# A change to a kernel

A Trainium2 kernel in Tile. Each change is traced through the code before it is run; then its result is given, and at the end why.

## The inputs

From the reference program:

~~~python
D_MODEL = 2048
BATCH = 1
SEQ = 256
DEPTH = 1
N_MEM = 256
BRANCH_W = 1024
N_BRANCH = 3
CHUNK = 128
SG_GROUPS = 8
SG_GROUP_W = BRANCH_W // SG_GROUPS
SSM_GROUP_W = 16
SSM_GROUPS = BRANCH_W // SSM_GROUP_W
SSM_STATE = 64
XA_HEADS = 4
XA_HEAD_DIM = BRANCH_W // XA_HEADS
N_IN = 7 * BRANCH_W + N_BRANCH * D_MODEL
EPS = 1e-6
DT_MIN = 1e-3
DT_MAX = 1e-1
EIG_CLIP = 1e-4
kernel_name = 'hybrid_sg_s5_memxattn_trunk'
_drawn_inputs = setup_inputs
def setup_inputs(seed: int = 0) -> dict:
    key = jax.random.key(seed)
    ks = jax.random.split(key, 26)
    f32 = jnp.float32
    def nrm(k, shape, scale):
        return jax.random.normal(k, shape, f32) * scale
    L, D, W = DEPTH, D_MODEL, BRANCH_W
    G, H, P = SSM_GROUPS, SSM_GROUP_W, SSM_STATE
    x = nrm(ks[0], (BATCH, SEQ, D), 1.0)
    mem = nrm(ks[1], (BATCH, N_MEM, D), 1.0)
    pre_norm_g = 1.0 + nrm(ks[2], (L, D), 0.05)
    post_norm_g = 1.0 + nrm(ks[3], (L, D), 0.05)
    mem_norm_g = 1.0 + nrm(ks[4], (L, D), 0.05)
    w_in = nrm(ks[5], (L, D, N_IN), D ** -0.5)
    sg_ln_g = 1.0 + nrm(ks[6], (L, W), 0.05)
    sg_ln_b = nrm(ks[7], (L, W), 0.01)
    sg_w = nrm(ks[8], (L, SG_GROUPS, CHUNK, CHUNK), 0.5 * CHUNK ** -0.5)
    sg_b = 1.0 + nrm(ks[9], (L, SG_GROUPS, CHUNK), 0.1)
    ssm_a_re = -0.5 + nrm(ks[10], (L, G, P), 0.01)
    ssm_a_im = jnp.broadcast_to(math.pi * jnp.arange(P, dtype=f32), (L, G, P))
    ssm_log_dt = jax.random.uniform(ks[11], (L, G), f32, math.log(DT_MIN), math.log(DT_MAX))
    ssm_b_re = nrm(ks[12], (L, G, P, H), (2 * H) ** -0.5)
    ssm_b_im = nrm(ks[13], (L, G, P, H), (2 * H) ** -0.5)
    ssm_c_re = nrm(ks[14], (L, G, H, P), P ** -0.5)
    ssm_c_im = nrm(ks[15], (L, G, H, P), P ** -0.5)
    ssm_d = nrm(ks[16], (L, G, H), 0.5)
    glu_w = nrm(ks[17], (L, W, W), W ** -0.5)
    glu_b = nrm(ks[18], (L, W), 0.01)
    xa_wk = nrm(ks[19], (L, D, W), D ** -0.5)
    xa_wv = nrm(ks[20], (L, D, W), D ** -0.5)
    w_branch = nrm(ks[21], (L, N_BRANCH, W, D), W ** -0.5)
    w_out = nrm(ks[22], (L, D, D), D ** -0.5)
    return {'x': x, 'mem': mem, 'pre_norm_g': pre_norm_g, 'post_norm_g': post_norm_g,
            'mem_norm_g': mem_norm_g, 'w_in': w_in, 'sg_ln_g': sg_ln_g, 'sg_ln_b': sg_ln_b,
            'sg_w': sg_w, 'sg_b': sg_b, 'ssm_a_re': ssm_a_re, 'ssm_a_im': ssm_a_im,
            'ssm_log_dt': ssm_log_dt, 'ssm_b_re': ssm_b_re, 'ssm_b_im': ssm_b_im,
            'ssm_c_re': ssm_c_re, 'ssm_c_im': ssm_c_im, 'ssm_d': ssm_d, 'glu_w': glu_w,
            'glu_b': glu_b, 'xa_wk': xa_wk, 'xa_wv': xa_wv, 'w_branch': w_branch, 'w_out': w_out}
def setup_inputs(seed=0):
    import zlib
    import numpy as np
    out = dict(_drawn_inputs(seed))
    spreads = {}
    factors = {'mem_norm_g': 8.0,
     'sg_ln_g': 29.974,
     'sg_ln_b': 200.0,
     'ssm_a_re': 64.0,
     'ssm_a_im': 30.184,
     'ssm_log_dt': 30.504,
     'ssm_b_re': 41.464,
     'ssm_b_im': 41.36,
     'ssm_c_re': 41.208,
     'ssm_c_im': 41.704,
     'glu_w': 26.779,
     'glu_b': 200.0,
     'sg_b': 5.263,
     'ssm_d': 3.41}
    for name, (base, spread) in spreads.items():
        noise = np.random.default_rng([zlib.crc32(name.encode()), seed]).standard_normal(out[name].shape)
        drawn = base * np.exp(spread * noise) if base else spread * noise
        out[name] = __import__('jax').numpy.asarray(drawn.astype(out[name].dtype))
    for name, factor in factors.items():
        out[name] = (out[name] * factor).astype(out[name].dtype)
    return out
~~~

## The kernel

This version passes the check below.

~~~python
import math
from contextlib import ExitStack
import concourse.bass as bass
import concourse.tile as tile
from concourse import mybir
from concourse.masks import make_identity
from concourse._compat import with_exitstack
F32 = mybir.dt.float32
F32R = mybir.dt.float32r
I32 = mybir.dt.int32
BF16 = mybir.dt.bfloat16
AF = mybir.ActivationFunctionType
ALU = mybir.AluOpType
AX = mybir.AxisListType
PSUM = bass.MemoryType.PSUM
P = 128
D = 2048
T = 256
W = 1024
NQ = 32
EPS = 1e-6
EIG_CLIP = 1e-4
LOG2E = 1.4426950408889634
LN2_HI = 0.693359375
LN2_LO = -2.12194440054690583e-4
INV2PI = 1.0 / (2.0 * math.pi)
PI2_1 = 6.28125
PI2_2 = 0.0019340515136718750
PI2_3 = 2.0 * math.pi - PI2_1 - PI2_2
RND = 12582912.0
AHEAD = 250
BEHIND = 0
NWARM = 8
VPAD = 112
CM_OFF = 352 // 4
RT = (0.7, 1.0, 0.5, 0.8, 0.4, 0.9, 1.45)
GELU_S = 2.0 * math.sqrt(2.0 / math.pi)
GELU_C = 0.044715
@with_exitstack
def trunk(ctx: ExitStack, tc: tile.TileContext, I, out):
    nc = tc.nc
    v, a, g, pe = nc.vector, nc.scalar, nc.gpsimd, nc.tensor
    xp = ctx.enter_context(tc.tile_pool(name="xp", bufs=1))
    xp.tile([P, 96], F32, name="xpad")
    const = ctx.enter_context(tc.tile_pool(name="const", bufs=1))
    big = ctx.enter_context(tc.tile_pool(name="big", bufs=1))
    rawp = ctx.enter_context(tc.tile_pool(name="rawp", bufs=3))
    hip = ctx.enter_context(tc.tile_pool(name="hip", bufs=3))
    wk = ctx.enter_context(tc.tile_pool(name="wk", bufs=2))
    s5p = ctx.enter_context(tc.tile_pool(name="s5p", bufs=2))
    s5c = ctx.enter_context(tc.tile_pool(name="s5c", bufs=1))
    accp = ctx.enter_context(tc.tile_pool(name="accp", bufs=2, space=PSUM))
    bup = ctx.enter_context(tc.tile_pool(name="bup", bufs=2, space=PSUM))
    yp = ctx.enter_context(tc.tile_pool(name="yp", bufs=1, space=PSUM))
    miscp = ctx.enter_context(tc.tile_pool(name="miscp", bufs=1, space=PSUM))
    ctx.enter_context(tc.manual_schedule(engines={mybir.EngineType.PE}))
    n_ = [0]
    def nm(s):
        n_[0] += 1
        return f"{s}_{n_[0]}"
    def slot(tag, shape, dt=F32):
        return big.tile(shape, dt, tag=tag, name=nm(tag))
    def small(shape, dt=F32):
        s = nm("sm")
        return const.tile(shape, dt, tag=s, name=s)
    def load(src):
        t = rawp.tile([P, 2048], F32, tag="raw", name=nm("raw"))
        nc.sync.dma_start(out=t, in_=src)
        return t
    def halves(off):
        t = hip.tile([P, 2 * 1024 + 128], F32R, tag="hl", name=nm("hl"))
        return t[:, off:off + 1024], t[:, off + 1024:off + 2048]
    def split(src, off=0):
        hi, lo = halves(off)
        with tc.high_priority(offset=AHEAD):
            split_to(hi, lo, src)
        return hi, lo
    def split_to(hi, lo, src):
        a.copy(out=hi, in_=src)
        v.tensor_tensor(out=lo, in0=src, in1=hi.bitcast(F32), op=ALU.subtract)
    def rsqrt(src, n):
        y = small([P, n])
        t = small([P, n])
        h = small([P, n])
        v.tensor_scalar(out=y.bitcast(I32), in0=src.bitcast(I32), scalar1=1, scalar2=None,
                        op0=ALU.arith_shift_right)
        v.tensor_scalar(out=y.bitcast(I32), in0=y.bitcast(I32), scalar1=-1.0, scalar2=float(0x5F3759DF),
                        op0=ALU.mult, op1=ALU.add)
        v.tensor_scalar(out=h, in0=src, scalar1=-0.5, scalar2=None, op0=ALU.mult)
        for _ in range(3):
            v.tensor_tensor(out=t, in0=y, in1=y, op=ALU.mult)
            v.tensor_tensor(out=t, in0=t, in1=h, op=ALU.mult)
            v.scalar_tensor_tensor(out=y, in0=t, scalar=1.5, in1=y, op0=ALU.add, op1=ALU.mult)
        return y
    def acc_tile():
        return accp.tile([P, 2, 512], F32, tag="acc", name=nm("acc"))
    warm = const.tile([P, 1], F32, name="warm")
    g.memset(warm, 0.0)
    a.activation(out=warm, in_=warm, func=AF.Sigmoid)
    vecs = const.tile([P, 48 + VPAD], F32, name="vecs")[:, 0:48]
    nc.scalar.dma_start(out=vecs, in_=I["vecs"])
    g_pre, g_mem, d_s5, glu_b = vecs[:, 0:16], vecs[:, 16:32], vecs[:, 32:40], vecs[:, 40:48]
    def norm_split(src, gv, dst, k0):
        for k in range(len(dst)):
            kk = k0 + k
            r = src[:, k * T:(k + 1) * T]
            a.activation(out=dst[k][:, 0], in_=r, func=AF.Copy, scale=gv[:, kk:kk + 1])
            v.scalar_tensor_tensor(out=dst[k][:, 1], in0=r, scalar=gv[:, kk:kk + 1],
                                   in1=dst[k][:, 0].bitcast(F32), op0=ALU.mult, op1=ALU.subtract)
    def cm_mm(ps, wh, wl, hl, first, last):
        if not first:
            pe.matmul(ps[:, 0:T], lhsT=wl, rhs=hl[:, 0], start=False, stop=False)
        pe.matmul(ps, lhsT=wh, rhs=hl.rearrange("p h t -> p (h t)"), start=first, stop=last)
        if first:
            pe.matmul(ps[:, 0:T], lhsT=wl, rhs=hl[:, 0], start=False, stop=False)
    def tm_mm(ps, wh, wl, hl, ts_, first, last):
        pe.matmul(ps, lhsT=hl[:, 0, ts_], rhs=wh, start=first, stop=False)
        pe.matmul(ps, lhsT=hl[:, 0, ts_], rhs=wl, start=False, stop=False)
        pe.matmul(ps, lhsT=hl[:, 1, ts_], rhs=wh, start=False, stop=last)
    bg = [iter(()), 0.0, []]
    def pump(credit):
        with tc.high_priority(offset=-BEHIND):
            pump_(credit)
    def pump_(credit):
        bg[1] += credit
        for gen in list(bg[2]):
            while True:
                c = next(gen, "end")
                if c == "end":
                    bg[2].remove(gen)
                    break
                if c is None:
                    break
                bg[1] -= c
        while bg[1] > 0:
            c = next(bg[0], "end")
            if c in (None, "end"):
                bg[1] = 0.0
                return
            bg[1] -= c
    rate = {"cm": 0.62, "tm": RT[6]}
    def cm_block(ps, raw, hl):
        for hf in range(2):
            wh, wl = split(raw[:, hf * 1024:(hf + 1) * 1024], CM_OFF)
            for k in range(8):
                kk = hf * 8 + k
                cm_mm(ps, wh[:, k * P:(k + 1) * P], wl[:, k * P:(k + 1) * P], hl[kk], kk == 0, kk == 15)
            pump(rate["cm"])
    def tm_quarter(acc, raw, hl, kq, nk):
        for hf in range(2):
            wh, wl = split(raw[:, hf * 1024:(hf + 1) * 1024])
            for k in range(2):
                kk = kq * 4 + hf * 2 + k
                sl = slice(k * 512, (k + 1) * 512)
                for tb in range(2):
                    tm_mm(acc[tb], wh[:, sl], wl[:, sl], hl[kk], slice(tb * P, (tb + 1) * P), kk == 0, kk == nk - 1)
            pump(rate["tm"])
    def fold(ps, bc):
        t = wk.tile([P, 2, T], F32, tag="w0", name=nm("f"))
        a.copy(out=t, in_=ps[:, :, T:2 * T])
        v.tensor_tensor(out=t, in0=ps[:, :, 0:T], in1=t, op=ALU.add)
        return t
    def cm_pairs(src, nblk, hl, evac):
        for bp in range(nblk // 2):
            ps = acc_tile()
            for b in range(2):
                cm_block(ps[:, b], load(src[2 * bp + b]), hl)
            evac(bp, ps)
    wz = wk.tile([P, 512], BF16, tag="w1", name="wz", padded_shape=[P, 1024])
    g.memset(wz, 0.0)
    wps = miscp.tile([P, 512], F32, tag="misc", name="wps")
    for _ in range(NWARM):
        pe.matmul(wps, lhsT=wz[:, 0:P], rhs=wz, start=True, stop=True)
    xhl = [xp.tile([P, 2, T], F32R, name=f"x{k}") for k in range(16)]
    u = slot("U", [P, 8, T])
    acc0 = [acc_tile(), acc_tile()]
    for pc in range(8):
        if pc < 3:
            raw = rawp.tile([P, 2, 768], F32, tag="raw", name=nm("st"), padded_shape=[P, 2, 1024])
        else:
            raw = slot(("H0", "H1", "H2", "H3", "M0")[pc - 3], [P, 2, 1024])[:, :, 0:768]
        wh, wl = (z.rearrange("p (q n) -> p q n", q=2) for z in halves(CM_OFF))
        parts = [slice(0, 1), slice(1, 2)]
        for q in parts if pc < 3 else [slice(0, 2)]:
            if pc == 0 and q.start == 0:
                nc.sync.dma_start(out=raw[:, q, 0:T], in_=I["start"][pc][:, q, 0:T])
                nc.sync.dma_start(out=raw[:, q, T:768], in_=I["start"][pc][:, q, T:768])
            else:
                nc.sync.dma_start(out=raw[:, q], in_=I["start"][pc][:, q])
        for q in parts:
            for k in range(q.start, q.stop):
                norm_split(raw[:, k, 0:T], g_pre, xhl[2 * pc + k:2 * pc + k + 1], 2 * pc + k)
            split_to(wh[:, q], wl[:, q], raw[:, q, T:768])
            for k in range(q.start, q.stop):
                for b in range(4):
                    ws = slice(b * P, (b + 1) * P)
                    kk = 2 * pc + k
                    cm_mm(acc0[b // 2][:, b % 2], wh[:, k, ws], wl[:, k, ws], xhl[kk], kk == 0, kk == 15)
    ident = const.tile([P, P], F32, name="ident")
    make_identity(nc, ident)
    sp = const.tile([P, 3, NQ], F32, name="sp")
    Cin = [s5p.tile([P, NQ, 16], F32, tag="E", name=nm("Cin")) for _ in range(2)]
    def rms_sq(src):
        ss = small([P, 2])
        r = load(src)
        for hf in range(2):
            rr = r[:, hf * 1024:(hf + 1) * 1024]
            a.activation(out=rr, in_=rr, func=AF.Square, accum_out=ss[:, hf:hf + 1])
        return ss
    nrm = {}
    def rms_row(key, sss, targets):
        ss = small([P, 2])
        for tb in range(2):
            v.tensor_tensor(out=ss[:, tb:tb + 1], in0=sss[tb][:, 0:1], in1=sss[tb][:, 1:2], op=ALU.add)
        ms = small([P, 2])
        v.tensor_scalar(out=ms, in0=ss, scalar1=1.0 / D, scalar2=EPS, op0=ALU.mult, op1=ALU.add)
        yield 0.3
        yield None
        rstd = rsqrt(ms, 2)
        yield 0.8
        yield None
        ones = wk.tile([P, P], F32, tag="w1", name=nm("ones"), padded_shape=[P, 512])
        g.memset(ones, 1.0)
        dg = wk.tile([P, T], F32, tag="w1", name=nm("dg"), padded_shape=[P, 512])
        for tb in range(2):
            v.tensor_scalar(out=dg[:, tb * P:(tb + 1) * P], in0=ident, scalar1=rstd[:, tb:tb + 1], scalar2=None,
                            op0=ALU.mult)
        yield 0.3
        yield None
        ps = miscp.tile([P, 512], F32, tag="misc", name=nm("bc"))
        for tb in range(2):
            ts_ = slice(tb * P, (tb + 1) * P)
            pe.matmul(ps[:, ts_], lhsT=ones, rhs=dg[:, ts_], start=True, stop=True)
        bc = const.tile([P, 1, T], F32, name=f"bc_{key}")
        yield None
        a.copy(out=bc[:, 0, :], in_=ps[:, 0:T])
        nrm[key] = (rstd, bc.broadcast_to([P, 2, T]))
        yield None
        for t, m in targets:
            for i in range(4):
                d = t[:, 2 * i:2 * i + 2, :]
                mul_to(d, d, nrm[key][1])
                yield 0.6
                yield None
            nrm[m] = True
    def mul_to(dst, t, bc):
        v.tensor_tensor(out=dst, in0=t, in1=bc, op=ALU.mult)
    mh = [slot(f"H{i}", [P, 4, 2, T], F32R) for i in range(4)]
    mhl = [mh[k // 4][:, k % 4] for k in range(16)]
    def mem_half(hf):
        r = slot(f"M{hf}", [P, 2048])
        nc.sync.dma_start(out=r, in_=I["memT"][:, hf])
        with tc.high_priority(offset=AHEAD):
            norm_split(r, g_mem, mhl[hf * 8:hf * 8 + 8], hf * 8)
    def fold_u(d, ps):
        a.copy(out=d, in_=ps[..., T:2 * T])
        v.tensor_tensor(out=d, in0=ps[..., 0:T], in1=d, op=ALU.add)
    b45 = [bup.tile([P, 512], F32, tag="bu", name=f"bx{i}") for i in (4, 5)]
    cm_block(b45[0], load(I["w_bx"][0]), xhl)
    for i in range(2):
        fold_u(u[:, 2 * i:2 * i + 2, :], acc0[i])
    cm_block(b45[1], load(I["w_bx"][1]), xhl)
    ps = acc_tile()
    cm_block(ps[:, 0], load(I["w_bx"][2]), xhl)
    for i in range(2):
        fold_u(u[:, 4 + i, :], b45[i])
    nc.sync.dma_start(out=sp, in_=I["s5p"])
    for i in range(2):
        nc.sync.dma_start(out=Cin[i], in_=I["s5c"][:, i])
    cm_block(ps[:, 1], load(I["w_bx"][3]), xhl)
    fold_u(u[:, 6:8, :], ps)
    cbt = s5c.tile([P, NQ, 2, 32], F32, tag="cb", name="cb")
    g.memset(cbt, 0.0)
    NB = 16
    base = s5c.tile([P, NQ, 2, NB], F32, name="ebase")
    s5r = const.tile([P, NQ], F32, name="s5r")
    pwr = const.tile([P, 8, 2, NQ], F32, name="pwr")
    def tsc(o, i, s1, s2, o0, o1=ALU.bypass):
        v.tensor_scalar(out=o, in0=i, scalar1=s1, scalar2=s2, op0=o0, op1=o1)
    def tt(o, i0, i1, op):
        v.tensor_tensor(out=o, in0=i0, in1=i1, op=op)
    def stt(o, i0, s, i1, o0, o1):
        v.scalar_tensor_tensor(out=o, in0=i0, scalar=s, in1=i1, op0=o0, op1=o1)
    def s5_tables():
        cnt = [0]
        tS = [s5p.tile([P, 16, NQ], F32, tag="s", name=nm("tS"), bufs=4) for _ in range(3)]
        def st():
            cnt[0] += 1
            return tS[(cnt[0] - 1) // 16][:, (cnt[0] - 1) % 16, :]
        def exp_parts(x):
            c = st()
            tsc(c, x, -87.0, 88.0, ALU.max, ALU.min)
            n = st()
            tsc(n, c, LOG2E, RND, ALU.mult, ALU.add)
            tsc(n, n, RND, None, ALU.subtract)
            r = st()
            stt(r, n, -LN2_HI, c, ALU.mult, ALU.add)
            stt(r, n, -LN2_LO, r, ALU.mult, ALU.add)
            pw = st()
            tsc(pw, r, 1.0 / math.factorial(9), None, ALU.mult)
            yield 0.6
            for k in range(8, 0, -1):
                stt(pw, pw, 1.0 / math.factorial(k), r, ALU.add, ALU.mult)
            s = st()
            tsc(s.bitcast(I32), n, 127.0, 8388608.0, ALU.add, ALU.mult)
            yield 0.9
            return s, pw
        ai = sp[:, 1, :]
        s, pw = yield from exp_parts(sp[:, 2, :])
        dt = st()
        stt(dt, pw, 1.0, s, ALU.add, ALU.mult)
        ar = st()
        tsc(ar, sp[:, 0, :], -EIG_CLIP, None, ALU.min)
        x = st()
        tt(x, ar, dt, ALU.mult)
        s, pw = yield from exp_parts(x)
        r = s5r
        stt(r, pw, 1.0, s, ALU.add, ALU.mult)
        em1 = st()
        tt(em1, pw, s, ALU.mult)
        stt(em1, s, -1.0, em1, ALU.add, ALU.add)
        th = st()
        tt(th, ai, dt, ALU.mult)
        n = st()
        tsc(n, th, INV2PI, RND, ALU.mult, ALU.add)
        tsc(n, n, RND, None, ALU.subtract)
        ph = st()
        stt(ph, n, -PI2_1, th, ALU.mult, ALU.add)
        stt(ph, n, -PI2_2, ph, ALU.mult, ALU.add)
        stt(ph, n, -PI2_3, ph, ALU.mult, ALU.add)
        tsc(ph, ph, 0.5, None, ALU.mult)
        yield 1.1
        z = st()
        tt(z, ph, ph, ALU.mult)
        sh = st()
        tsc(sh, z, 1.0 / math.factorial(13), None, ALU.mult)
        for k in (11, 9, 7, 5, 3):
            stt(sh, sh, (1.0 if (k // 2) % 2 == 0 else -1.0) / math.factorial(k), z, ALU.add, ALU.mult)
        stt(sh, sh, 1.0, ph, ALU.add, ALU.mult)
        yield 0.8
        ch = st()
        tsc(ch, z, -1.0 / math.factorial(14), None, ALU.mult)
        for k in (12, 10, 8, 6, 4, 2):
            stt(ch, ch, (1.0 if (k // 2) % 2 == 0 else -1.0) / math.factorial(k), z, ALU.add, ALU.mult)
        tsc(ch, ch, 1.0, None, ALU.add)
        yield 0.8
        c2 = st()
        stt(c2, sh, -2.0, sh, ALU.mult, ALU.mult)
        cs = st()
        tsc(cs, c2, 1.0, None, ALU.add)
        sn = st()
        stt(sn, sh, 2.0, ch, ALU.mult, ALU.mult)
        lre = st()
        tt(lre, em1, cs, ALU.mult)
        tt(lre, lre, c2, ALU.add)
        lim = st()
        tt(lim, r, sn, ALU.mult)
        den = st()
        t2 = st()
        tt(den, ar, ar, ALU.mult)
        tt(t2, ai, ai, ALU.mult)
        tt(den, den, t2, ALU.add)
        v.reciprocal(out=den, in_=den)
        yield 1.2
        fre = st()
        fim = st()
        tt(fre, lre, ar, ALU.mult)
        tt(t2, lim, ai, ALU.mult)
        tt(fre, fre, t2, ALU.add)
        tt(fre, fre, den, ALU.mult)
        tt(fim, lim, ar, ALU.mult)
        tt(t2, lre, ai, ALU.mult)
        tt(fim, fim, t2, ALU.subtract)
        tt(fim, fim, den, ALU.mult)
        yield 0.8
        t4 = [s5p.tile([P, NQ, 16], F32, tag="P1", name=nm("t4")) for _ in range(2)]
        q1 = [s5p.tile([P, NQ, NB], F32, tag="P2", name=nm("q1")) for _ in range(2)]
        fr = fre.unsqueeze(2).broadcast_to([P, NQ, 16])
        fi = fim.unsqueeze(2).broadcast_to([P, NQ, 16])
        for ri in range(2):
            tt(t4[0], Cin[0], fi if ri else fr, ALU.mult)
            tt(t4[1], Cin[1], fr if ri else fi, ALU.mult)
            yield 1.2
            for gl in range(2):
                hp = slice(gl * 64, gl * 64 + 64)
                hc = slice(gl * 16, gl * 16 + 16)
                if ri == 0:
                    tt(cbt[hp, :, 0, hc], t4[0][hp], t4[1][hp], ALU.subtract)
                else:
                    stt(cbt[hp, :, 1, hc], t4[0][hp], -1.0, t4[1][hp], ALU.mult, ALU.subtract)
                yield 0.6
        v.memset(base[:, :, 0, 0:1], 1.0)
        v.memset(base[:, :, 1, 0:1], 0.0)
        v.tensor_copy(out=pwr[:, 0, 0], in_=cs)
        v.tensor_copy(out=pwr[:, 0, 1], in_=sn)
        for lv in range(8):
            m = 1 << lv
            if m < NB:
                cr = pwr[:, lv, 0].unsqueeze(2).broadcast_to([P, NQ, m])
                ci = pwr[:, lv, 1].unsqueeze(2).broadcast_to([P, NQ, m])
                A, B = q1[0][:, :, 0:m], q1[1][:, :, 0:m]
                lo_, up = slice(0, m), slice(m, 2 * m)
                tt(A, base[:, :, 0, lo_], cr, ALU.mult)
                tt(B, base[:, :, 1, lo_], ci, ALU.mult)
                tt(base[:, :, 0, up], A, B, ALU.subtract)
                yield 3 * (0.06 + 0.033 * m)
                tt(A, base[:, :, 0, lo_], ci, ALU.mult)
                tt(B, base[:, :, 1, lo_], cr, ALU.mult)
                tt(base[:, :, 1, up], A, B, ALU.add)
                yield 3 * (0.06 + 0.033 * m)
            if lv < 7:
                cr, ci = pwr[:, lv, 0], pwr[:, lv, 1]
                tt(t2, ci, ci, ALU.mult)
                tt(pwr[:, lv + 1, 0], cr, cr, ALU.mult)
                tt(pwr[:, lv + 1, 0], pwr[:, lv + 1, 0], t2, ALU.subtract)
                stt(pwr[:, lv + 1, 1], cr, 2.0, ci, ALU.mult, ALU.mult)
                yield 0.4
    def s5_load(q):
        rw = s5p.tile([P, 2, P], F32, tag="rw", name=nm("sb"))
        if q < 2:
            g.tensor_copy(out=rw[:, 0, 0:1], in_=mhl[0][:, 0, 0:1].bitcast(F32))
        g.dma_start(out=rw, in_=I["s5b"][q])
        return rw
    def s5_prep(q, rw, hl):
        j = q % 4
        B4 = s5p.tile([P, 2, P], F32R, tag="B4", name=nm("B4"))
        U4 = s5p.tile([P, T], F32R, tag="U4", name=nm("U4"))
        if j == 0:
            hl = s5p.tile([P, 2, T], F32R, tag="uhl", name=nm("uhl"), bufs=1)
            split_to(hl[:, 0], hl[:, 1], u[:, q // 4, :])
            yield 0.35
        a.copy(out=B4, in_=rw)
        v.tensor_tensor(out=B4[64:P], in0=rw[64:P], in1=B4[64:P].bitcast(F32), op=ALU.subtract)
        yield 0.35
        for z in range(2):
            a.copy(out=U4[32 * z:32 * z + 32], in_=hl[32 * j:32 * j + 32, z].bitcast(F32))
        a.copy(out=U4[64:P], in_=U4[0:64].bitcast(F32))
        return B4, U4, hl
    def e_start(q):
        E = s5p.tile([P, 2, T], F32, tag="E", name=nm("E"))
        a.copy(out=E[:, :, 0:NB], in_=base[:, q])
        return E
    def e_level(E, q, lv):
        m = 1 << lv
        cr, ci = pwr[:, lv, 0, q:q + 1], pwr[:, lv, 1, q:q + 1]
        t = wk.tile([P, 2, m], F32, tag="w2", name=nm("t"), padded_shape=[P, 2, P])
        a.activation(out=t, in_=E[:, :, 0:m], func=AF.Copy, scale=ci)
        stt(E[:, 0, m:2 * m], E[:, 0, 0:m], cr, t[:, 1, :], ALU.mult, ALU.subtract)
        stt(E[:, 1, m:2 * m], E[:, 1, 0:m], cr, t[:, 0, :], ALU.mult, ALU.add)
        return 0.13 + 2 * m * 0.00104
    def bu_mm(B4, U4):
        bu = bup.tile([P, 2, T], F32, tag="bu", name=nm("bu"))
        for ri in range(2):
            pe.matmul(bu[:, ri, :], lhsT=B4[:, ri, :], rhs=U4, start=True, stop=True)
        return bu
    def s5_main():
        yield from s5_tables()
        while "u" not in nrm:
            yield None
        B4, U4, hl = yield from s5_prep(0, s5_load(0), None)
        rw = s5_load(1)
        E = e_start(0)
        for lv in range(4, 8):
            yield e_level(E, 0, lv)
        bu = bu_mm(B4, U4)
        B4, U4, hl = yield from s5_prep(1, rw, hl)
        rw = s5_load(2)
        ss = []
        pend = None
        for q in range(NQ):
            nE = e_start(q + 1) if q + 1 < NQ else None
            Er = E[:, 0:1, :].broadcast_to([P, 2, T])
            Ei = E[:, 1:2, :].broadcast_to([P, 2, T])
            p1 = s5p.tile([P, 2, T], F32, tag="P1", name=nm("p1"))
            p2 = s5p.tile([P, 2, T], F32, tag="P2", name=nm("p2"))
            if nE is not None:
                yield e_level(nE, q + 1, 4)
            tt(p1, bu, Er, ALU.mult)
            tt(p2, bu, Ei, ALU.mult)
            yield 1.2
            if nE is not None:
                yield e_level(nE, q + 1, 5)
            tt(p1[:, 0], p1[:, 0], p2[:, 1], ALU.add)
            tt(p1[:, 1], p1[:, 1], p2[:, 0], ALU.subtract)
            yield 0.7
            nbu = bu_mm(B4, U4) if q + 1 < NQ else None
            if q + 2 < NQ:
                B4, U4, hl = yield from s5_prep(q + 2, rw, hl)
                if q + 3 < NQ:
                    rw = s5_load(q + 3)
            rb = s5r[:, q:q + 1].broadcast_to([P, T])
            for ri in range(2):
                v.tensor_tensor_scan(out=p2[:, ri], data0=rb, data1=p1[:, ri], initial=0.0, op0=ALU.mult, op1=ALU.add)
            yield 1.2
            if pend is not None:
                yield from s5_gelu(*pend)
                pend = None
            if nE is not None:
                yield e_level(nE, q + 1, 6)
            tt(p1, p2, Er, ALU.mult)
            tt(p2, p2, Ei, ALU.mult)
            yield 1.2
            s = s5p.tile([P, 2, T], F32, tag="s", name=nm("s"), bufs=4)
            tt(s[:, 0], p1[:, 0], p2[:, 1], ALU.subtract)
            tt(s[:, 1], p1[:, 1], p2[:, 0], ALU.add)
            yield 0.7
            if nE is not None:
                yield e_level(nE, q + 1, 7)
            ss.append(s)
            if q % 4 == 3:
                yield None
                yield None
                cb = q // 4
                ps = yp.tile([P, T], F32, tag="y", name=nm("y"), padded_shape=[P, 512])
                for ri in range(2):
                    for j in range(4):
                        pe.matmul(ps[32 * j:32 * j + 32, :], lhsT=cbt[:, cb * 4 + j, ri, :], rhs=ss[j][:, ri, :],
                                  start=ri == 0, stop=ri == 1, tile_position=(0, 32 * j))
                pend = (cb, ps)
                ss = []
            E, bu = nE, nbu
        yield from s5_gelu(*pend)
        while "A" not in nrm:
            yield None
        yg = [slot("H2", [P, 4, 2, T], F32R), slot("H3", [P, 4, 2, T], F32R)]
        for k in range(4):
            d = yg[k // 2][:, 2 * (k % 2):2 * (k % 2) + 2]
            split_to(d[:, :, 0], d[:, :, 1], u[:, 2 * k:2 * k + 2, :])
            yield 0.7
        nrm["yg"] = [yg[k // 4][:, k % 4] for k in range(8)]
    def s5_gelu(cb, ps):
        y = u[:, cb, :]
        stt(y, y, d_s5[:, cb:cb + 1], ps, ALU.mult, ALU.add)
        t = wk.tile([P, T], F32, tag="w2", name=nm("gl"))
        a.activation(out=t, in_=y, func=AF.Square)
        yield 0.35
        tsc(t, t, GELU_C, 1.0, ALU.mult, ALU.add)
        tt(t, t, y, ALU.mult)
        a.activation(out=t, in_=t, func=AF.Sigmoid, scale=GELU_S)
        yield 0.5
        tt(y, y, t, ALU.mult)
        yield 0.35
    qT = slot("X0", [P, 8, T])
    bg[0] = s5_main()
    ssx, ssm = [], []
    def evac_q(bp, ps):
        fold_u(qT[:, 2 * bp:2 * bp + 2, :], ps)
        if bp < 2:
            mem_half(bp)
        else:
            ssx.append(rms_sq(I["x"][bp - 2]))
        if bp == 3:
            bg[2].append(rms_row("x", ssx, ((u, "u"), (qT, "q"))))
    rate["cm"] = RT[0]
    cm_pairs(I["w_xq"], 8, xhl, evac_q)
    rate["cm"] = RT[1]
    kT = slot("M0", [P, 8, T])
    vv = slot("M1", [P, 2, W])
    def evac_k(bp, ps):
        fold_u(kT[:, 2 * bp:2 * bp + 2, :], ps)
        if bp < 2:
            ssm.append(rms_sq(I["mem"][bp]))
        if bp == 3:
            bg[2].append(rms_row("m", ssm, ((kT, "k"),)))
    def tm_rows(src, hl, dst, key):
        for n in range(2):
            acc = acc_tile()
            for kq in range(4):
                tm_quarter([acc[:, 0], acc[:, 1]], load(src[n, kq]), hl, kq, 16)
            for tb in range(2):
                a.activation(out=dst[:, tb, n * 512:(n + 1) * 512], in_=acc[:, tb], func=AF.Copy,
                             scale=nrm[key][0][:, tb:tb + 1])
    cm_pairs(I["wk"], 8, mhl, evac_k)
    tm_rows(I["wv"], mhl, vv, "m")
    rstd_x, rx2 = nrm["x"]
    sx = slot("H0", [P, 8, T])
    def silu(ps, d):
        mul_to(d, fold(ps, rx2), rx2)
        t = wk.tile([P, 2, T], F32, tag="w0", name=nm("sl"))
        a.activation(out=t, in_=d, func=AF.Sigmoid)
        v.tensor_tensor(out=d, in0=d, in1=t, op=ALU.mult)
    yX = [slot("H2", [P, 4, 2, T], F32R), slot("H3", [P, 4, 2, T], F32R)]
    pT = slot("H1", [P, 4, 2, T])
    def attn(h):
        for _ in range(4 * h):
            yield None
        sc = miscp.tile([P, 2, T], F32, tag="misc", name=nm("sc"))
        for qb in range(2):
            for c in range(2):
                pe.matmul(sc[:, qb, :], lhsT=qT[:, 2 * h + c, qb * P:(qb + 1) * P], rhs=kT[:, 2 * h + c, :],
                          start=c == 0, stop=c == 1)
        yield None
        nb = small([P, 2])
        sm = small([P, 2])
        v.tensor_reduce(out=nb, in_=sc, axis=AX.X, op=ALU.max)
        v.tensor_scalar(out=nb, in0=nb, scalar1=-1.0 / 16.0, scalar2=None, op0=ALU.mult)
        p = wk.tile([P, 2, T], F32, tag="w1", name=nm("p"))
        for qb in range(2):
            a.activation(out=p[:, qb, :], in_=sc[:, qb, :], func=AF.Exp, scale=1.0 / 16.0, bias=nb[:, qb:qb + 1],
                         accum_out=sm[:, qb:qb + 1])
        yield 0.7
        yield None
        v.reciprocal(out=sm, in_=sm)
        for qb in range(2):
            v.tensor_scalar(out=p[:, qb, :], in0=p[:, qb, :], scalar1=sm[:, qb:qb + 1], scalar2=None, op0=ALU.mult)
        yield 0.6
        yield None
        tp = miscp.tile([P, 2, T], F32, tag="misc", name=nm("tp"))
        for mb in range(2):
            for qb in range(2):
                pe.transpose(tp[:, mb, qb * P:(qb + 1) * P], p[:, qb, mb * P:(mb + 1) * P], ident)
        yield None
        a.copy(out=pT[:, h], in_=tp)
    def attn_out(h):
        for _ in range(h):
            yield None
        po = miscp.tile([P, 2, T], F32, tag="misc", name=nm("po"))
        for c in range(2):
            for mb in range(2):
                pe.matmul(po[:, c, :], lhsT=vv[:, mb, (2 * h + c) * P:(2 * h + c + 1) * P], rhs=pT[:, h, mb, :],
                          start=mb == 0, stop=mb == 1)
        yield None
        t = wk.tile([P, 2, T], F32, tag="w1", name=nm("o"))
        d = sx[:, 2 * h:2 * h + 2, :]
        a.activation(out=t, in_=d, func=AF.Sigmoid)
        v.tensor_tensor(out=d, in0=po, in1=d, op=ALU.mult)
        yield 0.6
        v.tensor_tensor(out=t, in0=d, in1=t, op=ALU.mult)
        yield 0.6
        d = yX[h // 2][:, 2 * (h % 2):2 * (h % 2) + 2]
        split_to(d[:, :, 0], d[:, :, 1], t)
        yield 1.2
    def evac_xg(bp, ps):
        mul_to(sx[:, 2 * bp:2 * bp + 2, :], fold(ps, rx2), rx2)
    rate["cm"] = RT[2]
    bg[2].extend(attn(h) for h in range(4))
    cm_pairs(I["w_xg"], 8, xhl, evac_xg)
    bg[2].extend(attn_out(h) for h in range(4))
    mg = None
    def hls(tiles):
        return [tiles[k // 4][:, k % 4] for k in range(8)]
    def merge(n, yhl, sink):
        for c in range(4):
            G = acc_tile()
            for kq in range(4):
                tm_quarter([G[:, 0], G[:, 1]], load(I["w_gate"][n, c, kq]), xhl, kq, 16)
            assert not bg[2]
            Bp = acc_tile()
            sg = wk.tile([P, 2, 512], F32, tag="w0", name=nm("g"))
            for tb in range(2):
                a.activation(out=sg[:, tb], in_=G[:, tb], func=AF.Sigmoid, scale=rstd_x[:, tb:tb + 1])
            for kq in range(2):
                tm_quarter([Bp[:, 0], Bp[:, 1]], load(I["w_br"][n, c, kq]), yhl, kq, 8)
            sink(c, sg, Bp)
    def csl(c):
        return slice(c * 512, (c + 1) * 512)
    def sink_first(c, sg, Bp):
        for tb in range(2):
            v.tensor_tensor(out=mg[tb][:, csl(c)], in0=Bp[:, tb], in1=sg[:, tb], op=ALU.mult)
    def sink_mid(c, sg, Bp):
        v.tensor_tensor(out=sg, in0=Bp, in1=sg, op=ALU.mult)
        for tb in range(2):
            v.tensor_tensor(out=mg[tb][:, csl(c)], in0=mg[tb][:, csl(c)], in1=sg[:, tb], op=ALU.add)
    mgk = {}
    class Lazy:
        def __getitem__(self, tb):
            if tb not in mgk:
                mgk[tb] = slot(f"M{tb}", [P, D])
            return mgk[tb]
    mg = Lazy()
    merge(2, hls(yX), sink_first)
    vt = slot("H0", [P, 2, W])
    sgt = slot("H2", [P, 2, 8, P])
    sg_wT, sg_bb = sgt[:, 0], sgt[:, 1]
    nc.scalar.dma_start(out=sg_wT, in_=I["sg_wT"])
    nc.scalar.dma_start(out=sg_bb, in_=I["sg_b"].broadcast_to([P, 8, P]))
    g.affine_select(out=sg_wT, in_=sg_wT, pattern=[[0, 8], [1, P]], compare_op=ALU.is_ge, fill=0.0, base=0,
                    channel_multiplier=-1)
    lnr = slot("X0", [P, 2, W])
    nc.scalar.dma_start(out=lnr, in_=I["sg_ln"].broadcast_to([P, 2, W]))
    tm_rows(I["w_av"], xhl, vt, "x")
    zT = slot("H1", [P, 8, T])
    def layer_norm():
        for tb in range(2):
            st6 = small([P, 2, 6])
            mv = small([P, 2])
            for hf in range(2):
                v.bn_stats(out=st6[:, hf, :], in_=vt[:, tb, hf * 512:(hf + 1) * 512])
                yield 0.6
            v.bn_aggr(out=mv, in_=st6)
            ve = small([P, 1])
            v.tensor_scalar(out=ve, in0=mv[:, 1:2], scalar1=EPS, scalar2=None, op0=ALU.add)
            yield None
            rs = rsqrt(ve, 1)
            yield 1.0
            yield None
            for hf in range(2):
                h = slice(hf * 512, (hf + 1) * 512)
                tsc(vt[:, tb, h], vt[:, tb, h], mv[:, 0:1], rs, ALU.subtract, ALU.mult)
                tt(vt[:, tb, h], vt[:, tb, h], lnr[:, 0, h], ALU.mult)
                yield 0.9
                yield None
                tt(vt[:, tb, h], vt[:, tb, h], lnr[:, 1, h], ALU.add)
                yield 0.6
                yield None
    bg[2].append(layer_norm())
    yA = []
    def sg_z(bp):
        gg = 2 * bp
        ps = miscp.tile([P, 2, T], F32, tag="misc", name=nm("z"))
        for i in range(2):
            for tb in range(2):
                pe.matmul(ps[:, i, tb * P:(tb + 1) * P], lhsT=vt[:, tb, (gg + i) * P:(gg + i + 1) * P],
                          rhs=sg_wT[:, gg + i, :], start=True, stop=True)
        yield None
        t = wk.tile([P, 2, 2, P], F32, tag="w1", name=nm("zz"))
        for tb in range(2):
            v.tensor_tensor(out=t[:, :, tb, :], in0=ps[:, :, tb * P:(tb + 1) * P], in1=sg_bb[:, gg:gg + 2, :],
                            op=ALU.add)
        yield 0.7
        yield None
        t = t.rearrange("p g c t -> p g (c t)")
        v.tensor_tensor(out=t, in0=zT[:, gg:gg + 2, :], in1=t, op=ALU.mult)
        d = yA[bp // 2][:, 2 * (bp % 2):2 * (bp % 2) + 2]
        split_to(d[:, :, 0], d[:, :, 1], t)
        yield 1.2
    rate["cm"] = RT[3]
    cm_pairs(I["w_ag"], 8, xhl, lambda bp, ps: silu(ps, zT[:, 2 * bp:2 * bp + 2, :]))
    assert not bg[2] or next(bg[2][0], None) is None
    rate["cm"] = RT[4]
    yA += [slot("H3", [P, 4, 2, T], F32R), slot("X0", [P, 4, 2, T], F32R)]
    def evac_au(bp, ps):
        t = fold(ps, rx2)
        mul_to(t, t, rx2)
        d = zT[:, 2 * bp:2 * bp + 2, :]
        v.tensor_tensor(out=d, in0=d, in1=t, op=ALU.mult)
        bg[2].append(sg_z(bp))
    cm_pairs(I["w_au"], 8, xhl, evac_au)
    merge(0, hls(yA), sink_mid)
    nrm["A"] = True
    sb = slot("X0", [P, 8, T])
    rate["cm"] = RT[5]
    cm_pairs(I["w_bg"], 8, xhl, lambda bp, ps: silu(ps, sb[:, 2 * bp:2 * bp + 2, :]))
    sgB = [slot("H0", [P, D]), slot("H1", [P, D])]
    for c in range(4):
        G = acc_tile()
        for kq in range(4):
            tm_quarter([G[:, 0], G[:, 1]], load(I["w_gate"][1, c, kq]), xhl, kq, 16)
        for tb in range(2):
            a.activation(out=sgB[tb][:, csl(c)], in_=G[:, tb], func=AF.Sigmoid, scale=rstd_x[:, tb:tb + 1])
    for _ in bg[0]:
        pass
    ygl = nrm["yg"]
    yB = []
    for tag, n in (("s", 4), ("P1", 2), ("P2", 2)):
        yB += [s5p.tile([P, 2, T], F32R, tag=tag, name=nm("yB"), bufs=n) for _ in range(n)]
    for bp in range(4):
        ps = acc_tile()
        raw = load(I["glu"][bp])
        for b in range(2):
            wh, wl = split(raw[:, b * 1024:(b + 1) * 1024], CM_OFF)
            for k in range(8):
                cm_mm(ps[:, b], wh[:, k * P:(k + 1) * P], wl[:, k * P:(k + 1) * P], ygl[k], k == 0, k == 7)
        t = fold(ps, None)
        for i in range(2):
            a.activation(out=t[:, i, :], in_=t[:, i, :], func=AF.Sigmoid, bias=glu_b[:, 2 * bp + i:2 * bp + i + 1])
        b = slice(2 * bp, 2 * bp + 2)
        v.tensor_tensor(out=t, in0=t, in1=u[:, b, :], op=ALU.mult)
        v.tensor_tensor(out=t, in0=t, in1=sb[:, b, :], op=ALU.mult)
        for i in range(2):
            d = yB[2 * bp + i]
            split_to(d[:, 0], d[:, 1], t[:, i])
    mm = {}
    def mm_tile(i):
        if i not in mm:
            mm[i] = slot(("H2", "H3", "U", "X0")[i], [P, 4, 2, T], F32R)
        return mm[i]
    def merge_t(c):
        yield None
        yield None
        for hf in range(2):
            tp = miscp.tile([P, 2, T], F32, tag="misc", name=nm("mt"))
            for i in range(2):
                db = c * 4 + hf * 2 + i
                for tb in range(2):
                    pe.transpose(tp[:, i, tb * P:(tb + 1) * P], mg[tb][:, db * P:(db + 1) * P], ident)
            yield None
            d = mm_tile(c)[:, 2 * hf:2 * hf + 2]
            split_to(d[:, :, 0], d[:, :, 1], tp)
            if hf == 0:
                yield None
    for c in range(4):
        Bp = acc_tile()
        for kq in range(2):
            tm_quarter([Bp[:, 0], Bp[:, 1]], load(I["w_br"][1, c, kq]), yB, kq, 8)
        for tb in range(2):
            d = sgB[tb][:, csl(c)]
            v.tensor_tensor(out=d, in0=Bp[:, tb], in1=d, op=ALU.mult)
            v.tensor_tensor(out=mg[tb][:, csl(c)], in0=mg[tb][:, csl(c)], in1=d, op=ALU.add)
        bg[2].append(merge_t(c))
    mhl2 = [mm_tile(k // 4)[:, k % 4] for k in range(16)]
    gpost = s5c.tile([P, 1, D], F32, tag="cb", name="gpost")
    xo = [slot("H0", [P, D]), slot("H1", [P, D])]
    late = [(gpost, I["g_post"].broadcast_to([P, 1, D])), (xo[0], I["x"][0]), (xo[1], I["x"][1])]
    og = [slot("M0", [P, D]), slot("M1", [P, D])]
    ssq = small([P, 2, 5])
    ss = small([P, 2])
    def sq_out(tb, ps, n, cs):
        t = wk.tile([P, cs.stop - cs.start], F32, tag="w1", name=nm("sq"), padded_shape=[P, 512])
        a.activation(out=t, in_=ps, func=AF.Square, accum_out=ssq[:, tb, n:n + 1])
    def evac_out(tb, ps, n, cs):
        sq_out(tb, ps, n, cs)
        v.tensor_tensor(out=og[tb][:, cs], in0=ps, in1=gpost[:, 0, cs], op=ALU.mult)
    for n in range(3):
        acc = acc_tile()
        for kq in range(4):
            tm_quarter([acc[:, 0], acc[:, 1]], load(I["w_out"][n, kq]), mhl2, kq, 16)
            if (n * 4 + kq) in (1, 4, 7):
                dst, src = late.pop(0)
                nc.sync.dma_start(out=dst, in_=src)
        for tb in range(2):
            evac_out(tb, acc[:, tb], n, csl(n))
    def tm_k(ps, wh, wl, k, tb):
        tm_mm(ps, wh, wl, mhl2[k], slice(tb * P, (tb + 1) * P), k == 0, k == 15)
    acc = acc_tile()
    for kh in range(2):
        raw = load(I["w_out3"][0, kh])
        for hf in range(2):
            wh, wl = split(raw[:, hf * 1024:(hf + 1) * 1024])
            for k in range(4):
                for tb in range(2):
                    tm_k(acc[:, tb, 0:T], wh[:, k * T:(k + 1) * T], wl[:, k * T:(k + 1) * T], kh * 8 + hf * 4 + k, tb)
    for tb in range(2):
        evac_out(tb, acc[:, tb, 0:T], 3, slice(1536, 1792))
    v.tensor_reduce(out=ss, in_=ssq[:, :, 0:4], axis=AX.X, op=ALU.add)
    v.tensor_scalar(out=ss, in0=ss, scalar1=1.0 / D, scalar2=EPS, op0=ALU.mult, op1=ALU.add)
    a.activation(out=warm, in_=ss[:, 0:1], func=AF.Sqrt)
    ssn = small([P, 2])
    tsc(ssn, ss, -0.5, None, ALU.mult)
    wks = []
    for kh in range(2):
        raw = load(I["w_out3"][1, kh])
        for hf in range(2):
            src = raw[:, hf * 1024:(hf + 1) * 1024]
            if kh == 0 and hf == 0:
                for i in range(2):
                    wh = s5p.tile([P, 512], F32R, tag="s", name=nm("wh"), bufs=4)
                    wl = s5p.tile([P, 512], F32R, tag="s", name=nm("wl"), bufs=4)
                    split_to(wh, wl, src[:, i * 512:(i + 1) * 512])
                    wks += [(wh[:, k * T:(k + 1) * T], wl[:, k * T:(k + 1) * T]) for k in range(2)]
            else:
                wh, wl = split(src)
                wks += [(wh[:, k * T:(k + 1) * T], wl[:, k * T:(k + 1) * T]) for k in range(4)]
    at = [bup.tile([P, 512], F32, tag="bu", name=nm("oacc")) for _ in range(2)]
    ro = small([P, 2])
    ms = small([P, 2])
    rt = small([P, 2])
    for tb in range(2):
        ps = at[tb][:, 0:T]
        for k in range(16):
            tm_k(ps, wks[k][0], wks[k][1], k, tb)
        c = slice(tb, tb + 1)
        cs = slice(1792, 2048)
        sq_out(tb, ps, 4, cs)
        a.activation(out=rt[:, c], in_=ssq[:, tb, 4:5], func=AF.Sqrt, scale=1.0 / D, bias=ss[:, c])
        stt(ms[:, c], ssq[:, tb, 4:5], -0.5 / D, ssn[:, c], ALU.mult, ALU.add)
        v.reciprocal(out=ro[:, c], in_=rt[:, c])
        stt(rt[:, c], ro[:, c], ms[:, c], ro[:, c], ALU.mult, ALU.mult)
        stt(ro[:, c], rt[:, c], 1.5, ro[:, c], ALU.add, ALU.mult)
        edges = (0, 256, 768, 1280, 1792, 2048) if tb else (0, 1024, 1792, 2048)
        for lo_, hi_ in zip(edges, edges[1:]):
            ns = slice(lo_, hi_)
            if lo_ == 1792:
                tt(og[tb][:, ns], ps, gpost[:, 0, ns], ALU.mult)
            stt(og[tb][:, ns], og[tb][:, ns], ro[:, c], xo[tb][:, ns], ALU.mult, ALU.add)
            nc.sync.dma_start(out=out[tb, :, ns], in_=og[tb][:, ns])
def layouts(inp):
    import numpy as np
    f = {k: np.asarray(x) for k, x in inp.items()}
    o = {}
    def cm(w):
        nb = w.shape[1] // 128
        kb = w.shape[0] // 128
        return np.ascontiguousarray(w.reshape(kb, 128, nb, 128).transpose(2, 1, 0, 3).reshape(nb, 128, kb * 128))
    def cm2(w):
        nb = w.shape[1] // 256
        kb = w.shape[0] // 128
        return np.ascontiguousarray(
            w.reshape(kb, 128, nb, 2, 128).transpose(2, 1, 3, 0, 4).reshape(nb, 128, 2 * kb * 128))
    def tm(w):
        nn = w.shape[1] // 512
        kq = w.shape[0] // 512
        return np.ascontiguousarray(w.reshape(kq, 4, 128, nn, 512).transpose(3, 0, 2, 1, 4).reshape(nn, kq, 128, 2048))
    def colT(m, n):
        return np.ascontiguousarray(
            m.T.reshape(n, 16 // n, 128, 256).transpose(2, 0, 1, 3).reshape(128, n, 4096 // n))
    x, mem = f["x"][0], f["mem"][0]
    o["x"] = x.reshape(2, 128, 2048)
    o["mem"] = mem.reshape(2, 128, 2048)
    o["memT"] = colT(mem, 2)
    def chv(z):
        return z.reshape(-1, 128).T
    o["vecs"] = np.ascontiguousarray(np.concatenate(
        [chv(f["pre_norm_g"][0]), chv(f["mem_norm_g"][0]), chv(f["ssm_d"][0].reshape(-1)), chv(f["glu_b"][0])], axis=1))
    w = f["w_in"][0]
    for i, n in enumerate(("w_au", "w_av", "w_ag", "w_bx", "w_bg", "w_xq", "w_xg")):
        c = w[:, i * 1024:(i + 1) * 1024]
        if n == "w_bx":
            o["start"] = np.ascontiguousarray(np.concatenate(
                [x.T.reshape(8, 2, 128, 256), c[:, :512].reshape(8, 2, 128, 512)], axis=3).transpose(0, 2, 1, 3))
            c = c[:, 512:]
        o[n] = tm(c) if n == "w_av" else cm(c)
    o["w_gate"] = np.stack([tm(w[:, 7168 + n * 2048:7168 + (n + 1) * 2048]) for n in range(3)])
    o["w_br"] = np.stack([tm(f["w_branch"][0, n]) for n in range(3)])
    o["wk"] = cm(f["xa_wk"][0])
    o["wv"] = tm(f["xa_wv"][0])
    o["glu"] = cm2(f["glu_w"][0])
    wo = f["w_out"][0]
    o["w_out"] = tm(wo[:, :1536])
    o["w_out3"] = np.ascontiguousarray(
        wo[:, 1536:].reshape(2, 8, 128, 2, 256).transpose(3, 0, 2, 1, 4).reshape(2, 2, 128, 2048))
    o["sg_wT"] = np.ascontiguousarray(f["sg_w"][0].transpose(2, 0, 1))
    o["sg_b"] = f["sg_b"][0].reshape(1, 8, 128)
    o["sg_ln"] = np.stack([f["sg_ln_g"][0], f["sg_ln_b"][0]]).reshape(1, 2, 1024)
    o["g_post"] = f["post_norm_g"][0].reshape(1, 1, 2048)
    def gp(z):
        return z.reshape(32, 128).T
    o["s5p"] = np.ascontiguousarray(np.stack(
        [gp(f["ssm_a_re"][0]), gp(f["ssm_a_im"][0]), gp(np.repeat(f["ssm_log_dt"][0][:, None], 64, axis=1))], axis=1))
    o["s5c"] = np.ascontiguousarray(np.stack(
        [f[n][0].transpose(0, 2, 1).reshape(32, 128, 16).transpose(1, 0, 2) for n in ("ssm_c_re", "ssm_c_im")], axis=1))
    bt = np.zeros((8, 4, 4, 2, 16, 2, 2, 64), np.float32)
    for r, n in enumerate(("ssm_b_re", "ssm_b_im")):
        b = f[n][0].reshape(8, 4, 2, 64, 16)
        for gl in range(2):
            for z in range(4):
                bt[:, :, z, gl, :, r, gl, :] = b[:, :, gl].transpose(0, 1, 3, 2)
    o["s5b"] = np.ascontiguousarray(
        bt.reshape(32, 128, 2, 128))
    return o
def kernel(**inputs):
    import numpy as np
    import concourse.bacc as bacc
    from concourse.bass_utils import run_bass_kernel_spmd
    arrays = {k: np.ascontiguousarray(x) for k, x in layouts(inputs).items()}
    nc = bacc.Bacc("TRN2", target_bir_lowering=False, num_devices=1)
    I = {k: nc.dram_tensor(k, x.shape, mybir.dt.from_np(x.dtype), kind="ExternalInput").ap()
         for k, x in arrays.items()}
    out = nc.dram_tensor("y_out", (2, 128, 2048), F32, kind="ExternalOutput").ap()
    with tile.TileContext(nc) as tc:
        trunk(tc, I, out)
    r = run_bass_kernel_spmd(nc, [arrays], core_ids=[0])
    return np.asarray(r.results[0]["y_out"]).reshape(1, 256, 2048)
~~~

## The check

Each version is built for the chip and then run in the instruction-level simulator with its race detector on. The run must end, and the outputs must be finite and agree with the reference within bounds. A version can fail by a data race, a semaphore race, a deadlock, NaN or inf, wrong values, a read of memory that it has not written, or a refusal by the build. The simulator fills memory that was never written with NaN and refuses most reads of bytes that still belong to an earlier tile. Tile gives a tile its slot at its first write; tiles of one tag take their slots in the order in which the code first writes them, while other ready work may be reordered; a deadlock over slots is found when the kernel is built.

## Change 1, to the kernel above

~~~diff
--- before.py
+++ after.py
@@ -33,7 +33,7 @@
 NWARM = 8
 VPAD = 112
 CM_OFF = 352 // 4
-RT = (0.7, 1.0, 0.5, 0.8, 0.4, 0.9, 1.45)
+RT = (0.66, 0.94, 0.47, 0.75, 0.38, 0.85, 1.36)
 GELU_S = 2.0 * math.sqrt(2.0 / math.pi)
 GELU_C = 0.044715
 @with_exitstack
@@ -272,6 +272,7 @@
     cbt = s5c.tile([P, NQ, 2, 32], F32, tag="cb", name="cb")
     g.memset(cbt, 0.0)
     NB = 16
+    HT = T // 2
     base = s5c.tile([P, NQ, 2, NB], F32, name="ebase")
     s5r = const.tile([P, NQ], F32, name="s5r")
     pwr = const.tile([P, 8, 2, NQ], F32, name="pwr")
@@ -389,11 +390,11 @@
                 else:
                     stt(cbt[hp, :, 1, hc], t4[0][hp], -1.0, t4[1][hp], ALU.mult, ALU.subtract)
                 yield 0.6
-        v.memset(base[:, :, 0, 0:1], 1.0)
-        v.memset(base[:, :, 1, 0:1], 0.0)
+        v.tensor_copy(out=base[:, :, 0, 0], in_=ch)
+        v.tensor_copy(out=base[:, :, 1, 0], in_=sh)
         v.tensor_copy(out=pwr[:, 0, 0], in_=cs)
         v.tensor_copy(out=pwr[:, 0, 1], in_=sn)
-        for lv in range(8):
+        for lv in range(7):
             m = 1 << lv
             if m < NB:
                 cr = pwr[:, lv, 0].unsqueeze(2).broadcast_to([P, NQ, m])
@@ -408,7 +409,7 @@
                 tt(B, base[:, :, 1, lo_], cr, ALU.mult)
                 tt(base[:, :, 1, up], A, B, ALU.add)
                 yield 3 * (0.06 + 0.033 * m)
-            if lv < 7:
+            if lv < 6:
                 cr, ci = pwr[:, lv, 0], pwr[:, lv, 1]
                 tt(t2, ci, ci, ALU.mult)
                 tt(pwr[:, lv + 1, 0], cr, cr, ALU.mult)
@@ -438,16 +439,20 @@
         return B4, U4, hl
     def e_start(q):
         E = s5p.tile([P, 2, T], F32, tag="E", name=nm("E"))
-        a.copy(out=E[:, :, 0:NB], in_=base[:, q])
+        a.copy(out=E[:, :, HT:HT + NB], in_=base[:, q])
         return E
     def e_level(E, q, lv):
         m = 1 << lv
         cr, ci = pwr[:, lv, 0, q:q + 1], pwr[:, lv, 1, q:q + 1]
         t = wk.tile([P, 2, m], F32, tag="w2", name=nm("t"), padded_shape=[P, 2, P])
-        a.activation(out=t, in_=E[:, :, 0:m], func=AF.Copy, scale=ci)
-        stt(E[:, 0, m:2 * m], E[:, 0, 0:m], cr, t[:, 1, :], ALU.mult, ALU.subtract)
-        stt(E[:, 1, m:2 * m], E[:, 1, 0:m], cr, t[:, 0, :], ALU.mult, ALU.add)
+        lo_, up = slice(HT, HT + m), slice(HT + m, HT + 2 * m)
+        a.activation(out=t, in_=E[:, :, lo_], func=AF.Copy, scale=ci)
+        stt(E[:, 0, up], E[:, 0, lo_], cr, t[:, 1, :], ALU.mult, ALU.subtract)
+        stt(E[:, 1, up], E[:, 1, lo_], cr, t[:, 0, :], ALU.mult, ALU.add)
         return 0.13 + 2 * m * 0.00104
+    def e_mirror(E):
+        for ri, sgn in enumerate((1.0, -1.0)):
+            a.activation(out=E[:, ri, 0:HT], in_=E[:, ri, HT:T][:, ::-1], func=AF.Copy, scale=sgn)
     def bu_mm(B4, U4):
         bu = bup.tile([P, 2, T], F32, tag="bu", name=nm("bu"))
         for ri in range(2):
@@ -460,8 +465,9 @@
         B4, U4, hl = yield from s5_prep(0, s5_load(0), None)
         rw = s5_load(1)
         E = e_start(0)
-        for lv in range(4, 8):
+        for lv in range(4, 7):
             yield e_level(E, 0, lv)
+        e_mirror(E)
         bu = bu_mm(B4, U4)
         B4, U4, hl = yield from s5_prep(1, rw, hl)
         rw = s5_load(2)
@@ -505,7 +511,7 @@
             tt(s[:, 1], p1[:, 1], p2[:, 0], ALU.add)
             yield 0.7
             if nE is not None:
-                yield e_level(nE, q + 1, 7)
+                e_mirror(nE)
             ss.append(s)
             if q % 4 == 3:
                 yield None
~~~

### Trace

**Step 1. The diff, hunk by hunk.**
- `RT`: seven pump credits, each cut by about 6%.
- `HT = T // 2` = 128, a Python constant.
- `base` seed: two memsets (1, 0) become two VectorE copies from `ch` and `sh`, each [128, 32], into `base[:, :, 0, 0]` and `base[:, :, 1, 0]`.
- Power loop: `range(7)` and `lv < 6`; `pwr[:, 7]` is no longer produced.
- `e_start`: the 16 seed columns go to E columns 128:144.
- `e_level`: source and destination move up by 128; the `w2` tile stays.
- `e_mirror` (new): two ScalarE copies from E 128:256 reversed into 0:128, scaled +1 and -1.
- Prologue: levels 4 to 6, then the mirror. Main loop: level 7 is replaced by `e_mirror(nE)`.

No PSUM tile, tag, buffer count or DMA is altered.

**Step 2. `RT`.** Can a smaller credit trip an assert or reorder slots? In `pump_` the loop over `bg[2]` advances every generator to its next `None` whatever `bg[1]` holds, so the `assert not bg[2]` lines do not depend on credit. Credit only paces `bg[0]`, which is `s5_main`. Its waits on `"u"` and `"A"` yield `None`, and `for _ in bg[0]: pass` runs after `nrm["A"] = True`, so it always finishes before `nrm["yg"]` is read. The tags it writes during the run (`E`, `P1`, `P2`, `s`, `w2`, `bu`, `y`, `rw`, `B4`, `U4`, `uhl`) have no other user interleaved with it: `b45` in `bu` is written and folded before `bg[0]` is set, and `yB` and `oacc` come after the drain. A different interleaving therefore keeps each of those tags in its old order, and every tile's readers stand in the code before the write that needs its slot. PE follows code order, and that order is satisfiable.

**Step 3. Seeds `ch` and `sh`.** Are they still intact when copied? Counting `st()` calls: 5 in the first `exp_parts`, then `dt`, `ar`, `x` (8), 5 more (13), `em1`, `th`, `n`, `ph` (17), `z` 18, `sh` 19, `ch` 20, seven through `t2` (27), `fre`, `fim` (29). Every call hands out a fresh row of the 48, so `sh` and `ch` are rows 2 and 3 of `tS[1]`. No later line writes them: `c2` and `sn` only read them. `tS[1]` was already held until the power loop by `t2`, so its lifetime in tag `s` is not extended. Both copies are fp32, SBUF to SBUF, [128, 32], with an output step of 32 elements, all on partition 0 upward; that is legal for VectorE.

**Step 4. What the seeds mean.** `tsc(ph, ph, 0.5, ...)` halves the angle before the polynomials, so `sh` = sin(θ/2) and `ch` = cos(θ/2), with θ reduced to [-π, π]. `cs` = 1 - 2sh² and `sn` = 2·sh·ch are cos θ and sin θ. With c = ch + i·sh and w = cs + i·sn, c² = w holds on the reduced branch. The polynomials are used only to |π/2|, where the first dropped terms are below 1e-9.

**Step 5. Base build.** lv 0, m = 1: column 1 = c·w. lv 1: columns 2, 3 by w². lv 3, m = 8: columns 8:16 by w⁸. So base[j] = c·w^j for j = 0 to 15. Powers: lv 0 writes `pwr[1]`, and so on; lv 5 writes `pwr[6]`; lv 6 does nothing. Does anything read `pwr[7]`? `e_level` is called with 4, 5, 6 only, and the base loop reads 0 to 3, so no unwritten row is read.

**Step 6. E levels.** `e_start` writes 128:144. lv 4, m = 16: reads 128:144, writes 144:160. lv 5, m = 32: reads 128:160, writes 160:192. lv 6, m = 64: reads 128:192, writes 192:256, the tile's end. Real part: re·cr - im·ci through `t[:, 1, :]`; imaginary: im·cr + re·ci through `t[:, 0, :]`. `t` is at most [128, 2, 64], inside its padding of [P, 2, 128]. E[128+j] = c·w^j.

**Step 7. The mirror.** `E[:, ri, HT:T][:, ::-1]` gives column 255 first, so output column k takes input 255-k: column 127 takes 128, column 0 takes 255. Real is copied and imaginary negated, giving E[127-j] = conj(c·w^j). Source 128:256 and destination 0:128 are disjoint, so a forward or reversed walk meets no overlap. Together the writes cover all 256 columns before any full-width read, so neither NaN fill nor an older `Cin` tile's bytes can be reached.

**Step 8. Legality of the reversed read.** Partitions stay on dim 0; only the free step is -1. The Trainium skill's VectorE page counts step ±1 among the conditions of its packed mode, so an operand can step backwards on that engine; for ScalarE the Trainium skill does not say. Slicing with `::-1` also depends on code of the library that is not printed. This stays an open risk. The scale is a float immediate and `Copy` is already used with a scale.

**Step 9. Use of E.** p1 becomes bu·conj(E): re = bur·Er + bui·Ei, im = bui·Er - bur·Ei. The scan multiplies by r, then s = E·z. The result carries E[t]·conj(E[k]). For both indices in the upper half this is |c|²·w^(t-k). Across the middle, E[128]·conj(E[127]) = c·c = w. In the lower half, conj(c)·c times w^(t-k). The common phase cancels and |c|² is 1 to rounding, so values match.

**Step 10. Order around the mirror.** Prologue: levels 4, 5, 6, mirror, then the q = 0 loop reads E. At q = 0, nE gets 4, 5, 6 and then the mirror after the s sums, before `E, bu = nE, nbu`. A middle trip, q = 15, is the same. At q = 31 nE is `None` and the guard skips the mirror. Tile places semaphores between the VectorE level writes, the ScalarE mirror and the VectorE products, since all go through the one E tile. Slot reuse: `E` has two buffers, and E(q+2) starts after the last `tt` on E(q) in code.

**Step 11. Forecast.** Arithmetic, coverage, slots and asserts all close. The riskiest new access is the reversed ScalarE read in `e_mirror`; its range is closed by the lv 6 write of `up = slice(HT + m, HT + 2 * m)`, ending at 256. What remains is whether the builder takes the negative step. A pass is expected, with a build refusal as the next possibility.

Verdict before the run: it passes the check (chance of passing: 80 in 100).

### Result

The version passed the check. It also gave the right result on a Trainium2 chip.

## Why change 1 passed

A near version read memory that it had not written, or went out of bounds:

~~~text
RuntimeError: Attempt to read data for sbuf tensor E_128_1465 (id: 146) accessed memory that's potentially conflicting with
  - Cin_20_355 (line 202, id: 44)
~~~

From that version to this one (the hunks that bear on the fault; 4 others are left out):

~~~diff
--- before.py
+++ after.py
@@ -439,6 +440,5 @@
     def e_start(q):
         E = s5p.tile([P, 2, T], F32, tag="E", name=nm("E"))
-        a.copy(out=E[:, :, 0:NB], in_=base[:, q])
-        a.copy(out=E[:, 0, 0:128][:, ::-1], in_=E[:, 1, 128:256])
+        a.copy(out=E[:, :, HT:HT + NB], in_=base[:, q])
         return E
     def e_level(E, q, lv):
@@ -446,8 +446,12 @@
         cr, ci = pwr[:, lv, 0, q:q + 1], pwr[:, lv, 1, q:q + 1]
         t = wk.tile([P, 2, m], F32, tag="w2", name=nm("t"), padded_shape=[P, 2, P])
-        a.activation(out=t, in_=E[:, :, 0:m], func=AF.Copy, scale=ci)
-        stt(E[:, 0, m:2 * m], E[:, 0, 0:m], cr, t[:, 1, :], ALU.mult, ALU.subtract)
-        stt(E[:, 1, m:2 * m], E[:, 1, 0:m], cr, t[:, 0, :], ALU.mult, ALU.add)
+        lo_, up = slice(HT, HT + m), slice(HT + m, HT + 2 * m)
+        a.activation(out=t, in_=E[:, :, lo_], func=AF.Copy, scale=ci)
+        stt(E[:, 0, up], E[:, 0, lo_], cr, t[:, 1, :], ALU.mult, ALU.subtract)
+        stt(E[:, 1, up], E[:, 1, lo_], cr, t[:, 0, :], ALU.mult, ALU.add)
         return 0.13 + 2 * m * 0.00104
+    def e_mirror(E):
+        for ri, sgn in enumerate((1.0, -1.0)):
+            a.activation(out=E[:, ri, 0:HT], in_=E[:, ri, HT:T][:, ::-1], func=AF.Copy, scale=sgn)
     def bu_mm(B4, U4):
         bu = bup.tile([P, 2, T], F32, tag="bu", name=nm("bu"))
@@ -462,6 +466,7 @@
         rw = s5_load(1)
         E = e_start(0)
-        for lv in range(4, 8):
+        for lv in range(4, 7):
             yield e_level(E, 0, lv)
+        e_mirror(E)
         bu = bu_mm(B4, U4)
         B4, U4, hl = yield from s5_prep(1, rw, hl)
@@ -507,5 +512,5 @@
             yield 0.7
             if nE is not None:
-                yield e_level(nE, q + 1, 7)
+                e_mirror(nE)
             ss.append(s)
             if q % 4 == 3:
~~~

The easiest place to break is the read of E's upper half that fills the lower half. `e_mirror` reads `E[:, ri, HT:T][:, ::-1]`, columns 128 to 255, so all of them must be written under the same E tile first. `e_start` writes 128:144. Levels 4, 5 and 6 then write 144:160, 160:192 and 192:256 through `up = slice(HT + m, HT + 2 * m)`. Both calls stand after level 6: the prologue one after `range(4, 7)`, the other where level 7 stood.

The near version shows what that placing prevents. Its `e_start` ran `a.copy(out=E[:, 0, 0:128][:, ::-1], in_=E[:, 1, 128:256])` when only columns 0:16 of the new tile had been written. `Cin` shares tag `E`, and the message says that the read of `E_128_1465` conflicts with `Cin_20_355`. The deciding rule comes from the check: the simulator refuses most reads of bytes that still belong to an earlier tile.

The values hold because the seed is (`ch`, `sh`), the half angle c with c² = w. With the lower half the conjugate mirror, E[128]·conj(E[127]) is c·c = w, so phases still advance by one step across the middle.

The trace in hindsight. The forecast was right. Steps 6 and 7 decided it: the upper half is complete before the reversed read, and both halves before any full-width read. Recounted: `sh` and `ch` are calls 19 and 20, rows 2 and 3 of `tS[1]`; lv 5 writes `pwr[6]`; level 6 ends at column 256. Step 8 rested on unprinted library code, and the run settles it: the step of -1 builds on ScalarE and gives right values, on the chip too. Step 2's list of the tags that `s5_main` writes is not complete: `yg` also writes `H2` and `H3`, but only after the wait on `"A"`, so smaller credits cannot move those writes ahead of `merge(0)`. Step 2 also left out the read of `mhl[0]` in `s5_load`; with these credits it too stands in the code before the reuse of `H0` by `sx`.

To carry over. When a change fills part of a tile from another part of the same tile, list the column ranges written under that tile's name before the copy, and check that they cover all it reads, above all where the slot held another tile before.
